# A change to a kernel

A Trainium2 kernel in Tile. Each change is traced through the code before it is run; then its result is given, and at the end why.

## The inputs

From the reference program:

~~~python
D_MODEL = 1024
BATCH = 1
SEQ = 256
DEPTH = 2
CHUNK = 64
Q_BLOCK = 128
NORM_EPS = 1e-6
RWKV_HEADS = 8
RWKV_HEAD_DIM = 64
RWKV_WIDTH = RWKV_HEADS * RWKV_HEAD_DIM
DECAY_LORA = 64
ICLR_LORA = 64
GATE_LORA = 128
DECAY_SCALE = math.exp(-0.5)
LNX_EPS = 64e-5
MLA_HEADS = 8
Q_LORA = 384
KV_LORA = 256
QK_NOPE = 64
QK_ROPE = 32
V_HEAD = 64
ROPE_THETA = 10000.0
D_FF = 2816
N_EXPERTS = 8
TOP_K = 2
D_FF_EXPERT = 3584
N_DENSE = (DEPTH + 1) // 2
N_MOE = DEPTH // 2
SHIFT_SIZES = (RWKV_WIDTH, RWKV_WIDTH, RWKV_WIDTH, DECAY_LORA, ICLR_LORA, GATE_LORA)
REST_SIZES = (Q_LORA, KV_LORA, QK_ROPE, D_MODEL, D_MODEL)
SHIFT_WIDTH = sum(SHIFT_SIZES)
IN_WIDTH = SHIFT_WIDTH + sum(REST_SIZES)
kernel_name = 'hybrid_rwkv7_mla_moe_adaln_block'
~~~

The reference program's inputs, by name, type and shape:

~~~text
x: float32 [1, 256, 1024]
c: float32 [1, 1024]
positions: int32 [1, 256]
ada_w: float32 [2, 2, 1024, 3072]
ada_b: float32 [2, 2, 3072]
norm_mix: float32 [2, 1024]
norm_ffn: float32 [2, 1024]
norm_final: float32 [1024]
w_in: float32 [2, 1024, 4512]
tshift_mu: float32 [2, 1792]
w0: float32 [2, 512]
w_up: float32 [2, 64, 512]
a0: float32 [2, 512]
a_up: float32 [2, 64, 512]
g_up: float32 [2, 128, 512]
k_k: float32 [2, 512]
k_a: float32 [2, 512]
r_k: float32 [2, 8, 64]
lnx_g: float32 [2, 512]
lnx_b: float32 [2, 512]
rwkv_out: float32 [2, 512, 1024]
q_norm: float32 [2, 384]
w_qb: float32 [2, 384, 768]
kv_norm: float32 [2, 256]
w_kvb: float32 [2, 256, 1024]
mla_out: float32 [2, 512, 1024]
w_o: float32 [2, 1024, 1024]
ffn_w1: float32 [1, 1024, 2816]
ffn_w3: float32 [1, 1024, 2816]
ffn_w2: float32 [1, 2816, 1024]
router_w: float32 [1, 1024, 8]
router_b: float32 [1, 8]
moe_w1: float32 [1, 8, 1024, 3584]
moe_w3: float32 [1, 8, 1024, 3584]
moe_w2: float32 [1, 8, 3584, 1024]
~~~

## The kernel

This version passes the check below. Parts that the changes do not touch are left out, as marked.

~~~python
import math
from contextlib import ExitStack
import numpy as np
import concourse.bass as bass
import concourse.tile as tile
from concourse import mybir
from concourse._compat import with_exitstack
import concourse._compat as _compat
def _warn_once_fixed(msg, *args, **kwargs):
    kwargs.pop("level", None)
_compat.warn_once_per_call_stack = _warn_once_fixed
_compat.log.warn_once_per_call_stack = _warn_once_fixed
# ... lines 13 to 21 left out
OP = mybir.AluOpType
# ... lines 23 to 25 left out
D = 1024
T = 256
KB = D // 128
RW = 512
NE = 8
DFF = 2816
DFE = 3584
EPS = 1e-6
LNX_EPS = 64e-5
DECAY_SCALE = math.exp(-0.5)
QK_SCALE = 96 ** -0.5
CAP = 128
def _consts():
# ... lines 39 to 60 left out
    late = {}
# ... lines 62 to 74 left out
(CST, _off0), (CST2, _off1) = _consts()
# ... lines 76 to 91 left out
PRM_OFF["norm_final"] = (_o, 8)
# ... lines 93 to 95 left out
def _pack_params(inp):
    cols = np.empty((128, NPRM), np.float32)
    def put(key, v):
        o, w = PRM_OFF[key]
        cols[:, o:o + w] = np.asarray(v).reshape(w, 128).T
    for l in range(2):
        for n, _ in _PRM:
            put((n, l), inp[n][l])
        for s in range(2):
            put(("ada_b", l, s), inp["ada_b"][l, s])
    put("norm_final", inp["norm_final"])
    put("c", inp["c"][0])
    return cols
class Stream:
    def __init__(self, k, pool, name, raw, bufs, piece, pbufs, ahead, ppool=None, more=()):
        self.k, self.pool, self.ppool, self.name = k, pool, ppool or pool, name
        self.raw, self.bufs, self.piece, self.pbufs, self.ahead = raw, bufs, piece, pbufs, ahead
        self.more = more
        self.tiles, self.units, self.loaded, self.split, self.pos = [], [], 0, 0, 0
    def add(self, key, ap, n, piece=None, rep=None, whole=False):
        piece = n if whole else piece or self.piece
        r = len(self.tiles)
        self.tiles.append([ap, n, None])
        for o in range(0, n, piece):
            self.units.append([key, r, o, min(piece, n - o), rep, whole, None])
        return -(-n // piece)
    def load(self, upto):
        while self.loaded < min(upto, len(self.tiles)):
            t = self.tiles[self.loaded]
            k = self.loaded - self.bufs
            if 0 <= k < len(self.more):
                raw = self.more[k]()
            else:
                raw = self.pool.tile([128, self.raw], F32, name=self.name + "r", tag=self.name + "r", bufs=self.bufs)
            dst = raw[:, :t[1]]
            if len(t[0].shape) == 3:
                dst = dst.rearrange("p (a b) -> p a b", a=t[0].shape[1])
            self.k.nc.sync.dma_start(dst, t[0])
            t[2] = raw
            self.loaded += 1
    def used(self, u):
        if u + 1 == len(self.units) or self.units[u + 1][1] > self.units[u][1]:
            r, b, m = self.units[u][1], self.bufs, len(self.more)
            self.load(r + 1 + b + m if r < b else max(2 * b + m, r + 1 + b))
    def splits(self, upto):
        nc = self.k.nc
        while self.split < min(upto, len(self.units)):
            u = self.units[self.split]
            _, r, o, n, rep, whole, _ = u
            self.load(r + 1)
            if not whole:
                src = self.tiles[r][2][:, o:o + n]
                hi = self.ppool.tile([128, self.piece], F32R, name=self.name + "h", tag=self.name + "h", bufs=self.pbufs)
                lo = self.ppool.tile([128, self.piece], F32R, name=self.name + "l", tag=self.name + "l", bufs=self.pbufs)
                if rep:
                    n *= 4
                    src = src.rearrange("p (a b) -> p a b", b=rep).unsqueeze(2).to_broadcast([128, n // (4 * rep), 4, rep])
                    self.k.split(hi[:, :n].rearrange("p (a r b) -> p a r b", r=4, b=rep),
                                 lo[:, :n].rearrange("p (a r b) -> p a r b", r=4, b=rep), src)
# ... lines 155 to 183 left out
class K:
    def __init__(self, ctx, tc, I, out, dbg):
        self.ctx, self.tc, self.nc, self.I, self.out = ctx, tc, tc.nc, I, out
        self.dbg = dbg or {}
    def c(self, name):
        i, o, w = CST_OFF[name]
        return (self.cst2 if i else self.cst)[:, o:o + w]
    def p(self, *key):
        o, w = PRM_OFF[key if len(key) > 1 else key[0]]
        return self.prm[:, o:o + w]
# ... lines 194 to 196 left out
    def split(self, hi, lo, src):
        self.nc.scalar.activation(hi, src, AF.Copy)
        self.nc.vector.tensor_sub(lo, src, hi.bitcast(F32))
# ... lines 200 to 204 left out
    def rsqrt(self, src, n, eps, scale=1.0):
# ... lines 206 to 210 left out
        v.tensor_scalar(m, src, scale, eps, op0=OP.mult, op1=OP.add)
# ... lines 212 to 214 left out
        for _ in range(3):
# ... lines 216 to 219 left out
    def pg(self, name):
        return self.psg.tile([128, 512], F32, name=name, tag="pg")
# ... lines 222 to 232 left out
        ps = self.pg("ada")
# ... lines 234 to 255 left out
    def ada_aside(self, l, s, ch):
        eng = self.nc.gpsimd if ADA_POOL else self.nc.vector
        mod = self.mods[l, s]
        acc = self.ws.pool.tile([128, 512], F32, name="adaT", tag="adaT", bufs=1)
        for t in range(4):
            rv = self.ws.take(("ada", l, s, ch), 2)
# ... lines 262 to 267 left out
            self.ws.taken()
            if t < 3:
                yield 0.0
        def end():
            pc = self.pc("adac")
            for q in range(4):
                self.nc.tensor.matmul(pc[:, q:q + 1], acc[:, q * 128:q * 128 + 128], self.c("one"),
                                      start=q == 0, stop=q == 3, skip_group_check=True)
            self.nc.vector.tensor_add(mod[:, ch * 4:ch * 4 + 4], pc[:, :4],
                                      self.p("ada_b", l, s)[:, ch * 4:ch * 4 + 4])
        self.later.append(end)
        yield 0.4
    def late(self, n=None):
        for f in self.later[:n]:
            f()
        del self.later[:n]
    def square(self, kb, sq=None, direct=2):
        nc = self.nc
        if kb == 0 and self.sums is None:
            self.sums = self.pg("rms")
        sv = self.sums[:, :4].rearrange("p (a b) -> p a b", a=2)
        v, act = nc.vector, nc.scalar
        if kb == 0:
            self.sq = self.work.tile([128, T], F32, name="sqs", tag="sqs", bufs=1)
            act.activation(self.sq, self.xT[:, kb, :], AF.Square)
            return
        if sq is None:
            sq = self.work.tile([128, T], F32, name="sq", tag="sq", bufs=3)
        act.activation(sq, self.xT[:, kb, :], AF.Square)
        if kb < KB - direct:
            v.tensor_add(self.sq, self.sq, sq)
            if kb < KB - direct - 1:
                return
            sq = self.sq
        def end():
            for tt in range(2):
                nc.tensor.matmul(sv[:, tt, :], sq[:, tt * 128:tt * 128 + 128], self.c("c1024"),
                                 start=kb < KB - direct and tt == 0, stop=kb == KB - 1, skip_group_check=True)
        self.later.append(end)
    def scale(self):
        self.late()
        sv = self.sums[:, :4].rearrange("p (a b) -> p a b", a=2)
        self.sums = None
# ... lines 311 to 314 left out
        for tt in range(2):
# ... lines 316 to 318 left out
    def modulated(self, mod, gname, l, rb, kbs, h):
# ... lines 320 to 325 left out
        for kb in kbs:
            u = self.work.tile([128, T], F32, name="hu", tag="sq", bufs=3)
            hi, lo = h[0][kb], h[1][kb]
# ... lines 329 to 338 left out
        for _ in gen:
# ... lines 340 to 342 left out
    def plan(self, key, ap, nkb, ncol, piece=512):
# ... lines 344 to 349 left out
        ps = ps.rearrange("p (a t) -> p a t", a=2)
# ... lines 351 to 361 left out
    def setup(self):
        nc, ctx, tc, I = self.nc, self.ctx, self.tc, self.I
        self.keep = ctx.enter_context(tc.tile_pool(name="keep", bufs=1))
        self.small = ctx.enter_context(tc.tile_pool(name="small", bufs=2))
        self.work = ctx.enter_context(tc.tile_pool(name="work", bufs=2))
        self.psg = ctx.enter_context(tc.tile_pool(name="psg", bufs=2, space=PSUM))
        self.dram = ctx.enter_context(tc.tile_pool(name="dram", bufs=2, space=DRAM))
        self.mods, self.later, self.sums = {}, [], None
        self.prm = self.keep.tile([128, NPRM], F32, name="prm")
        nc.sync.dma_start(self.prm, I["prm"])
        self.xT = self.keep.tile([128, KB, T], F32, name="xT")
        self.cst = self.keep.tile([128, CST.shape[1]], F32, name="cst")
        pos = self.keep.tile([128, 2], I32, name="pos")
# ... lines 375 to 381 left out
        with tc.tile_pool(name="angle", bufs=1, side="right") as w:
# ... lines 383 to 388 left out
        for tt in range(2):
# ... lines 390 to 411 left out
    def mix_plan(self, l):
        I, w = self.I, self.I["w_in"][l]
# ... lines 414 to 469 left out
    def mix(self, l, order):
        nc, tc = self.nc, self.tc
        with ExitStack() as st:
# ... lines 473 to 475 left out
            self.rp = st.enter_context(tc.tile_pool(name=f"rp{l}", bufs=1, reuse_waits="tile"))
            self.pc = self.pr_
            self.sta = ExitStack()
            self.ra = self.sta.enter_context(tc.tile_pool(name=f"ra{l}", bufs=1, reuse_waits="tile"))
# ... lines 480 to 483 left out
            now, need = 0.0, None
            while dense or chains:
                ready = [c for c in chains if c[1] is None or c[1] in self.done]
                first = min(ready, key=lambda c: c[0], default=None)
# ... lines 488 to 510 left out
    def dense(self, l, st, order):
        nc, tc, I = self.nc, self.tc, self.I
# ... lines 513 to 527 left out
            def f(ps):
                if c == 0:
                    self.pk, self.ksq = self.e4("pk"), self.e4("ksq")
                for b in range(2):
                    j = 2 * c + b
                    shifted(self.pk[:, j, :], ps[:, b, :], 4 + j)
                    act.activation(self.ksq[:, j, :], self.pk[:, j, :], AF.Square, scale=self.p("k_k", l)[:, j:j + 1])
                if c:
                    self.done.add("k")
            return f
        def ev_r(c):
            def f(ps):
                if c == 0:
                    self.pr = self.e4("pr")
                for b in range(2):
                    shifted(self.pr[:, 2 * c + b, :], ps[:, b, :], 2 * c + b)
                if c:
                    self.done.add("r")
            return f
        def ev_v(c):
            def f(ps):
                if c == 0:
                    self.pv = self.rp.tile([128, 4, T], F32, name="pv")
                for b in range(2):
                    shifted(self.pv[:, 2 * c + b, :], ps[:, b, :], 8 + 2 * c + b)
                if c:
                    self.done.add("v")
            return f
        def onto(c):
            mod = self.mods[l, 0]
            def f(ps):
                if c == 0:
                    hg = self.hg = self.small.tile([128, 8], F32, name="hg", tag="hg")
                    v.tensor_scalar(hg, mod[:, 16:24], 0.5, None, op0=OP.mult)
                for b in range(2):
                    kb = 2 * c + b
                    v.scalar_tensor_tensor(self.xT[:, kb, :], ps[:, b, :], self.hg[:, kb:kb + 1], self.xT[:, kb, :],
                                           op0=OP.mult, op1=OP.add)
                    self.square(kb)
                if l == 1:
                    self.route(c)
# ... lines 569 to 571 left out
            def f(ps):
                t = gates[x, c] = gp[0].tile([128, 2, T], F32, name="g" + x, tag="g" + x, bufs=4)
                act.activation(t, ps, AF.Tanh, scale=0.5)
            return f
        def gated(x, c):
            def f(ps):
                g = gates[x, c]
                v.scalar_tensor_tensor(g, g, 1.0, ps, op0=OP.add, op1=OP.mult)
                if c not in merged:
                    merged[c] = g
                    return
                v.tensor_add(g, g, merged[c])
                if not mhl[0]:
                    self.halves(mhl)
                for b in range(2):
                    self.split(mhl[0][2 * c + b], mhl[1][2 * c + b], g[:, b, :])
            return f
        def make(n):
# ... lines 590 to 601 left out
            if n in ("ka", "qa0", "qa1", "kr"):
                if not lr:
                    lr.append(ExitStack())
                    self.lr = lr[0].enter_context(tc.tile_pool(name=f"lr{l}", bufs=1, side="right", reuse_waits="tile"))
# ... lines 606 to 620 left out
        for n, units in order:
            if n == "!scale":
                rs = self.scale()
            elif n == "!spread":
                rb = self.spread(rs)
# ... lines 626 to 629 left out
            elif n == "!kr":
                rs = self.rsqrt(self.ssv[:, :, :, 0], 4, EPS)
# ... lines 632 to 634 left out
            elif n == "!mp":
                yield "beside"
                self.mp = st.enter_context(tc.tile_pool(name=f"mp{l}", bufs=1, reuse_waits="tile"))
                self.done.add("mp")
            elif n == "!gates":
# ... lines 640 to 642 left out
                gp.append(gst.enter_context(tc.tile_pool(name=f"gp{l}", bufs=1, side="right", reuse_waits="tile")))
# ... lines 644 to 671 left out
    def rwkv(self, l):
        nc, I = self.nc, self.I
        v, act, pe = nc.vector, nc.scalar, nc.tensor
        ra, rp, e4 = self.ra, self.rp, self.e4
        ident = self.c("ident")
        def flat(t):
# ... lines 678 to 703 left out
        for tt in range(2):
# ... lines 705 to 735 left out
        pk, sq = self.pk, self.ksq
        ps = self.pr_("hn")
        sv = ps[:, :16].rearrange("p (a h) -> p a h", a=2)
        b8 = self.c("bones8").rearrange("p (j h) -> p j h", j=4)
        for tt in range(2):
# ... lines 741 to 743 left out
        rs = self.rsqrt(ps[:, :16], 16, 1e-12).rearrange("p (a h) -> p a h", a=2)
# ... lines 745 to 750 left out
        kk = e4("kk")
# ... lines 752 to 768 left out
        v.scalar_tensor_tensor(ta, ta, 1.0, kk, op0=OP.add, op1=OP.mult)
# ... lines 770 to 835 left out
        ps = self.pr_("Y0")
# ... lines 837 to 851 left out
        ps = self.pr_("M0")
# ... lines 853 to 859 left out
        ps = self.pr_("Y1")
# ... lines 861 to 868 left out
        ps = self.pr_("T21")
# ... lines 870 to 886 left out
        for tt in range(2):
# ... lines 888 to 945 left out
            rs = self.rsqrt(yss, 8, LNX_EPS, 1.0 / 64)
# ... lines 947 to 962 left out
    def beside(self, l):
# ... lines 964 to 967 left out
        ident, pv, sg = self.c("ident"), self.pv, self.sg
        def flat(t):
            return t.rearrange("p j t -> p (j t)")
        act.activation(sg, sg, AF.Tanh, scale=0.5)
# ... lines 972 to 1013 left out
    def lowrank(self, l, n, his, los):
# ... lines 1015 to 1027 left out
        def f(ps):
            g = self.p(gname, l)
            for b in range(b0, b0 + nb):
                x = ps[:, b - b0, :]
                sq = self.work.tile([128, T], F32, name="msq", tag="sq", bufs=3)
                act.activation(sq, x, AF.Square)
                act.activation(dst[:, 0, b, :], x, AF.Copy, scale=g[:, b:b + 1])
                v.scalar_tensor_tensor(dst[:, 1, b, :], x, g[:, b:b + 1], dst[:, 0, b, :].bitcast(F32),
                                       op0=OP.mult, op1=OP.subtract)
                def end(b=b, sq=sq):
                    for tt in range(2):
                        pe.matmul(self.ssv[:, w, tt, :], sq[:, tt * 128:tt * 128 + 128], self.c(cn),
                                  start=n == "ka" and b == 0 and tt == 0, stop=b == last, skip_group_check=True)
                self.later.append(end)
        return self.proj((l, n), his, los, f, **(dict(ncol=128, per=4) if n == "qa1" else {}))
    def keys(self, l, ch):
        nc, mp, rs = self.nc, self.mp, self.rsk
# ... lines 1045 to 1048 left out
        ps = [self.pj_("kv") for _ in range(2)]
        for kb in range(2):
# ... lines 1051 to 1055 left out
            if kb:
                for tt in range(2):
                    p4 = ps[tt].rearrange("p (h d) -> p h d", h=4)
                    nc.scalar.activation(self.k4[:, tt, ch * 4:ch * 4 + 4, 0:64], p4[:, :, 0:64], AF.Copy,
                                         scale=rs[:, 2 + tt:3 + tt])
# ... lines 1061 to 1063 left out
    def queries(self, l, ch):
        if ch == 0:
            self.q = self.mp.tile([128, 2, 768], F32, name="q")
        ps = self.pj_("pj").rearrange("p (a t) -> p a t", a=2)
        for kb in range(3):
# ... lines 1069 to 1073 left out
            if kb == 2:
                for tt in range(2):
                    self.nc.scalar.activation(self.q[:, tt, ch * 256:(ch + 1) * 256], ps[:, tt, :], AF.Copy,
                                              scale=self.rsk[:, tt:tt + 1])
            yield 6 * MM
    def attend(self, l):
        nc, I = self.nc, self.I
        v, act, pe = nc.vector, nc.scalar, nc.tensor
        ident = self.c("ident")
        yield "mp"
        mp, kr = self.mp, self.kr
        ps = self.pa_("krT")
        for tt in range(2):
# ... lines 1087 to 1111 left out
        es, eTs, qk = {}, {}, {}
# ... lines 1113 to 1116 left out
        def turn(hp):
            out = []
            for src, n in ((k4, "kT"), (q4, "qT")):
                ps = self.pa_("qkT")
                for a in range(2):
                    for tt in range(2):
                        pe.transpose(ps[0:96, (a * 2 + tt) * 128:(a * 2 + tt + 1) * 128], src[:, tt, hp * 2 + a, :], ident)
                dst = both[n][hp % 2]
                dv = dst[0:96].rearrange("p a t -> p (a t)")
                if n == "qT":
                    act.activation(dv, ps[0:96], AF.Copy)
                else:
                    v.tensor_copy(dv, ps[0:96])
                out.append(dst)
            qk[hp] = out
        def scores(hp, tt):
# ... lines 1133 to 1141 left out
            rs = self.small.tile([128, 2], F32, name="rsum", tag="rsum")
# ... lines 1143 to 1148 left out
        def turned(hp, tt):
            nt = tt + 1
            pt = self.pa_("pT")
            for a in range(2):
                for kt in range(nt):
                    i = a * nt + kt
                    pe.transpose(pt[:, i * 128:i * 128 + 128], es[hp, tt][:, a, kt * 128:kt * 128 + 128], ident)
            eT = eTs[hp, tt] = mp.tile([128, 4, 128], F32, name="eT", tag="eT", bufs=2)
            act.activation(eT[:, :2 * nt, :].rearrange("p i q -> p (i q)"), pt[:, :256 * nt], AF.Copy)
# ... lines 1158 to 1184 left out
    def ffn_plan(self):
        I = self.I
        nfb = DFF // 128
        def ada(tiles):
            for key, ap, n, kw in tiles:
                self.ws.add(key, ap, n, **kw)
        ada(self.ada_plan(0, 1, 4))
        steps = [t for x in AFTER for t in self.ada_plan(*x)]
        for fb in range(nfb + 1):
            for w in ("ffn_w1", "ffn_w3", "ffn_w2"):
                if w == "ffn_w2":
                    if fb:
                        self.ws.add((w, fb - 1), I[w][(fb - 1) * 128:fb * 128, :], 1024, 512)
                elif fb < nfb:
                    self.ws.add((w, fb), I[w][fb], 1024, 512)
                if self.ffn_step(fb, w):
                    ada([steps.pop(0)])
    def ffn_step(self, fb, w):
        return 2 <= fb < 16 and w != "ffn_w2"
    def ffn(self):
        nc, tc = self.nc, self.tc
# ... lines 1206 to 1217 stand in the diff
            fp = st.enter_context(tc.tile_pool(name="fp", bufs=2))
            acc = [psa.tile([128, 2, T], F32, name=f"acc{i}") for i in range(4)]
            self.pc = lambda name: psh.tile([128, 2, T], F32, name="psh")[:, 0, :]
            for i, _ in enumerate(self.aside(self.ada(0, 1, 4))):
                if i == 1:
                    rs = self.scale()
            rb = self.spread(rs)
            his, los = h = [], []
            for _ in self.modulated(mod, "norm_ffn", 0, rb, range(KB), h):
                pass
            behind = None
            ada = self.aside(x for a in AFTER for x in self.ada(*a))
            for fb in range(nfb + 1):
                if fb < nfb:
                    ps = psh.tile([128, 2, T], F32, name="psh")
                    for i, w in enumerate(("ffn_w1", "ffn_w3")):
                        for k0 in (0, 4):
                            whi, wlo = self.ws.take((w, fb), 4)
                            for k in range(4):
                                kb = k0 + k
                                self.mm3(ps[:, i, :], whi[:, k, :], wlo[:, k, :], his[kb], los[kb],
                                         start=kb == 0 and i == 0, stop=kb == KB - 1)
                        if self.ffn_step(fb, w):
                            next(ada)
                if behind:
                    ahi, alo = behind
                    for b0 in (0, 4):
                        whi, wlo = self.ws.take(("ffn_w2", fb - 1), 4)
# ... lines 1246 to 1249 left out
                if fb < nfb:
# ... lines 1251 to 1256 left out
                    self.split(ahi, alo, a)
                    behind = ahi, alo
            self.late()
            for kb in range(KB):
                v.scalar_tensor_tensor(self.xT[:, kb, :], acc[kb // 2][:, kb % 2, :], mod[:, 16 + kb:17 + kb],
                                       self.xT[:, kb, :], op0=OP.mult, op1=OP.add)
                self.square(kb)
        self.dump("x2_0", self.xT)
    def route_begin(self, st, l):
        nc, tc = self.nc, self.tc
        mod = self.mods[l, 1]
# ... lines 1268 to 1274 stand in the diff
        nc.vector.scalar_tensor_tensor(self.gs, mod[:, 8:16], 1.0, self.p("norm_ffn", l), op0=OP.add, op1=OP.mult)
        self.sb = pool.tile([128, 8], F32, name="sb")
        ps = self.pg("sb")[:, :8]
        for kb in range(KB):
            nc.tensor.matmul(ps, mod[:, kb:kb + 1].to_broadcast([128, 128]), rw[:, kb, :], start=kb == 0, stop=kb == KB - 1)
        nc.vector.tensor_add(self.sb, ps, rb)
        self.lT = self.pr_("lgT")[0:8, :T]
    def route(self, c):
        v, act, pe = self.nc.vector, self.nc.scalar, self.nc.tensor
        x = [self.xg.tile([128, 2, T], F32R, name=f"xg{i}", tag=f"xg{i}") for i in range(2)]
        for b in range(2):
            kb = 2 * c + b
            act.activation(x[0][:, b, :], self.xT[:, kb, :], AF.Copy, scale=self.gs[:, kb:kb + 1])
            v.scalar_tensor_tensor(x[1][:, b, :], self.xT[:, kb, :], self.gs[:, kb:kb + 1], x[0][:, b, :].bitcast(F32),
                                   op0=OP.mult, op1=OP.subtract)
        def logits():
            for b in range(2):
                kb = 2 * c + b
                for i in range(4):
                    pe.matmul(self.lT, self.rs2[i // 2][:, kb, :], x[i % 2][:, b, :], start=kb == 0 and i == 0,
                              stop=kb == KB - 1 and i == 3)
        def turn():
            for i in range(2):
                pt = self.pa_("xgT").rearrange("p (t b d) -> p t b d", t=2, b=2)
                for tt in range(2):
                    for b in range(2):
                        pe.transpose(pt[:, tt, b, :], x[i][:, b, tt * 128:tt * 128 + 128].bitcast(F32), self.c("ident"))
                dst = self.ht[i][:, :, c * 256:c * 256 + 256].rearrange("p t (b d) -> p t b d", b=2)
                if i and c < 3:
                    v.tensor_copy(dst, pt)
                else:
                    act.activation(dst, pt, AF.Copy)
        self.later += [logits, turn]
    def route_end(self):
        self.lgT = self.work.tile([128, T], F32, name="lgT", tag="sq", bufs=3)[0:8]
        self.nc.scalar.activation(self.lgT, self.lT, AF.Copy)
    def moe(self, l):
        nc, tc, I = self.nc, self.tc, self.I
# ... lines 1313 to 1320 stand in the diff
        ws.load(ws.bufs + len(ws.more))
        ws.splits(4)
        ps = self.pg("lg")
        lv = ps[:, :16].rearrange("p (a e) -> p a e", a=2)
        for tt in range(2):
            pe.transpose(lv[:, tt, :], self.lgT[:, tt * 128:tt * 128 + 128], self.c("ident")[0:8, 0:8])
        rs = self.scale()
        self.rs = [mk.tile([128, 2], F32R, name=f"rs{i}") for i in range(2)]
        def t28(name):
            return mk.tile([128, 2, 8], F32, name=name)
        def t21(name):
            return mk.tile([128, 2, 1], F32, name=name)
        lg, w, rank, ind = t28("lg"), t28("lw"), t28("rank"), t28("ind")
        for tt in range(2):
            v.scalar_tensor_tensor(lg[:, tt, :], lv[:, tt, :], rs[:, tt:tt + 1], self.sb, op0=OP.mult, op1=OP.add)
        self.split(*self.rs, rs)
        self.dump("lg", lg)
        cmp, eq = (self.work.tile([128, T], F32, name=n, tag="sq", bufs=3)[:, :128]
                   .rearrange("p (a b c) -> p a b c", a=2, b=8) for n in ("cmp", "eq"))
        mine, other = (x.to_broadcast([128, 2, 8, 8]) for x in (lg.unsqueeze(3), lg.unsqueeze(2)))
        v.tensor_tensor(eq, other, mine, op=OP.is_equal)
        v.tensor_tensor(cmp, other, mine, op=OP.is_gt)
        v.tensor_mul(eq, eq, self.c("first").rearrange("p (a b) -> p a b", a=8).unsqueeze(1).to_broadcast([128, 2, 8, 8]))
        v.tensor_add(cmp, cmp, eq)
        v.tensor_reduce(rank, cmp, axis=AX.X, op=OP.add)
        v.tensor_scalar(ind, rank, 2.0, None, op0=OP.is_lt)
        ps = self.pg("pos")
# ... lines 1348 to 1350 left out
        pos = t28("place")
        v.tensor_copy(pos.rearrange("p a e -> p (a e)"), ps[:, :16])
        comb = t28("comb")
        mxc = mk.tile([1, 1], I32, name="mxc")
        def weights():
            d, p1, p2 = t21("d"), t21("p1"), t21("p2")
            ohs, ms = [], []
            for r in range(2):
                m, oh = t21(f"m{r}"), t28(f"oh{r}")
                v.tensor_scalar(oh, rank, float(r), None, op0=OP.is_equal)
                v.tensor_mul(w, oh, lg)
                v.tensor_reduce(m, w, axis=AX.X, op=OP.add)
                ohs.append(oh)
                ms.append(m)
# ... lines 1365 to 1369 left out
            v.tensor_mul(comb, ohs[0], p1.to_broadcast([128, 2, 8]))
            v.tensor_mul(w, ohs[1], p2.to_broadcast([128, 2, 8]))
            v.tensor_add(comb, comb, w)
            self.dump("comb", comb)
            over = mk.tile([1, 8], F32, name="over")
            ps = self.pg("cnt")
            pe.matmul(ps[0:32, 0:8], self.c("ones")[:, 0:32], ind[:, 0, :], start=True, stop=False)
            pe.matmul(ps[0:32, 0:8], self.c("ones")[:, 0:32], ind[:, 1, :], start=False, stop=True)
            v.tensor_copy(over, ps[0:1, 0:8])
            v.tensor_reduce(mxc, over, axis=AX.X, op=OP.max)
        self.later.append(weights)
        self.comb, self.ind, self.pos, self.gate2, self.shift2 = comb, ind, pos, mod[:, 16:24], mod[:, 0:8]
# ... lines 1382 to 1443 stand in the diff
        seq = [(e, f) for e in range(NE) for f in range(nf)]
        for x, y in zip(seq + [None], [None] + seq):
            if x:
                e, f = x
                for w in ("moe_w1", "moe_w3"):
                    for k0 in (0, 4):
                        ws.add((w, e, f), I[w][e, k0 * 128:k0 * 128 + 512, f * 512:f * 512 + 512]
                               .rearrange("(k p) n -> p k n", p=128), 2048)
            if y:
                e, f = y
                for k0 in (0, 2):
                    r = f * 512 + k0 * 128
                    ap = I["moe_w2"][e, r:r + 256, :]
                    if y == seq[-1]:
# ... lines 1458 to 1464 stand in the diff
        def up(e, f, hg, wsl, behind):
            i = e % 2
            hps = []
            for w in ("moe_w1", "moe_w3"):
                if behind and w == "moe_w3":
                    behind[2] = turned(behind[2])
                ps = self.pshh.tile([128, 512], F32, name="ph", tag="p" + w)
                for k0 in range(0, 8, 2):
# ... lines 1473 to 1478 stand in the diff
                                 start=kb == 0, stop=kb == 7)
                hps.append(ps)
            a = self.ex.tile([128, 512], F32, name="ea", tag="ea", bufs=1)
            act.activation(a, hps[0], AF.Silu)
            v.scalar_tensor_tensor(a, a, wsl[:, i:i + 1], hps[1], op0=OP.mult, op1=OP.mult)
            return a
        def turned(a):
            pt = self.pg("aT")
            for k in range(4):
                pe.transpose(pt[:, k * 128:k * 128 + 128], a[:, k * 128:k * 128 + 128], self.c("ident"))
            ahi = self.ex.tile([128, 512], F32R, name="eahi", tag="eahi", bufs=1)
            alo = self.ex.tile([128, 512], F32R, name="ealo", tag="ealo", bufs=1)
            self.split(ahi, alo, pt)
            return ahi, alo
        def down(e, f, aT, py, selT, then=None):
            ahi, alo = aT
            ends, last = f == nf - 1, e == NE - 1 and f == nf - 1
            for p in range(4):
                whi, wlo = ws.take(("moe_w2", e, f), 2)
                for j in range(2):
                    c, kk = (p // 2, p % 2 * 2 + j) if last else (j, p)
                    self.mm3(py[c], ahi[:, kk * 128:kk * 128 + 128], alo[:, kk * 128:kk * 128 + 128],
                             whi[:, j, :], wlo[:, j, :], start=f == 0 and kk == 0, stop=ends and kk == 3)
                if then and p == 0:
                    then[2] = turned(then[2])
                if ends and p == 1:
                    y = self.ef("ey").rearrange("p (i c n) -> p i c n", i=2, c=2)
                if last and p == 1:
# ... lines 1507 to 1542 stand in the diff
                a = up(e, f, hg, wsl, behind)
                now = [e, f, a, py, selT]
                if behind:
# ... lines 1546 to 1552 stand in the diff
        g = self.p("norm_final")
        ps = [self.psy.tile([128, 512], F32, name=f"py{c}", tag=f"py{c}") for c in range(2)]
        ps += [self.pg("fo") for _ in range(2)]
        for kb in range(KB):
            o = self.es.tile([128, 2048], F32, name="er", tag="er", bufs=10)[:, :T]
            act.activation(o, self.xT[:, kb, :], AF.Copy, scale=g[:, kb:kb + 1])
            for tt in range(2):
                pe.transpose(ps[2 * (kb // 4) + tt][:, kb % 4 * 128:kb % 4 * 128 + 128], o[:, tt * 128:tt * 128 + 128], self.c("ident"))
        rs = self.scale()
        for q in range(2):
            for tt in range(2):
                o = self.es.tile([128, 2048], F32, name="er", tag="er", bufs=10)[:, :512]
                if tt:
                    v.tensor_scalar(o, ps[2 * q + tt], rs[:, tt:tt + 1], None, op0=OP.mult)
                else:
                    act.activation(o, ps[2 * q + tt], AF.Copy, scale=rs[:, tt:tt + 1])
                (nc.sync, nc.scalar)[tt].dma_start(self.out[tt * 128:tt * 128 + 128, q * 512:q * 512 + 512], o)
    def run(self, stop=None):
        tc = self.tc
        self.setup()
        self.hx = self.ctx.enter_context(tc.tile_pool(name="hx", bufs=1, side="right"))
        with ExitStack() as st:
            wp = st.enter_context(tc.tile_pool(name="wp", bufs=2))
            self.ws = Stream(self, wp, "w", 1024, 5, 512, 4, 3)
            orders = [self.mix_plan(0)]
            self.ffn_plan()
            orders.append(self.mix_plan(1))
            sq = [], []
            self.halves(sq)
            for kb in range(KB):
                self.square(kb, sq[1][kb].bitcast(F32), 0)
# ... lines 1584 to 1592 left out
def tile_kernel(ctx: ExitStack, tc: tile.TileContext, I, out, dbg=None, stop=None):
    K(ctx, tc, I, out, dbg).run(stop)
def tiled(w, n):
    L, kk, nn = w.shape
    return np.ascontiguousarray(w.reshape(L, kk // 128, 128, nn // n, n).transpose(0, 3, 2, 1, 4)).reshape(
        L, nn // n, 128, kk // 128 * n)
def layout(inputs):
# ... lines 1600 to 1602 left out
    first = [1536, 512, 768, 0, 256, 1024, 1280, 2176, 1792]
# ... lines 1604 to 1634 left out
def kernel(**inputs):
# ... lines 1636 to 1639 left out
    I = {k: nc.dram_tensor(f"in_{k}_dram", a.shape, mybir.dt.from_np(a.dtype), kind="ExternalInput").ap()
# ... lines 1641 to 1646 left out
~~~

## The check

Each version is built for the chip and then run in the instruction-level simulator with its race detector on. The run must end, and the outputs must be finite and agree with the reference within bounds. A version can fail by a data race, a semaphore race, a deadlock, NaN or inf, wrong values, a read of memory that it has not written, or a refusal by the build. The simulator fills memory that was never written with NaN and refuses most reads of bytes that still belong to an earlier tile. Tile gives a tile its slot at its first write; tiles of one tag take their slots in the order in which the code first writes them, while other ready work may be reordered; a deadlock over slots is found when the kernel is built.

## Change 1, to the kernel above

~~~diff
--- before.py
+++ after.py
@@ -1206,12 +1206,6 @@
         v, act = nc.vector, nc.scalar
         mod = self.mods[0, 1]
         nfb = DFF // 128
-        I = self.I
-        self.cst2 = self.keep.tile([128, CST2.shape[1]], F32, name="cst2")
-        nc.gpsimd.dma_start(self.cst2, I["cst2"])
-        self.router = self.keep.tile([128, 8, 8], F32, name="rw"), self.keep.tile([128, 8], F32, name="rb")
-        nc.gpsimd.dma_start(self.router[0], I["router_w"].rearrange("(k p) e -> p k e", p=128))
-        nc.gpsimd.dma_start(self.router[1], I["router_b"].partition_broadcast(128))
         with ExitStack() as st:
             psa = st.enter_context(tc.tile_pool(name="psacc", bufs=1, space=PSUM))
             psh = st.enter_context(tc.tile_pool(name="psh", bufs=2, space=PSUM))
@@ -1268,7 +1262,11 @@
         pool = self.ctx.enter_context(tc.tile_pool(name="ht", bufs=1, side="right", reuse_waits="tile"))
         self.xg = st.enter_context(tc.tile_pool(name="xg", bufs=1, side="right", reuse_waits="tile"))
         self.ht = [pool.tile([128, 2, D], F32R, name=f"ht{i}") for i in range(2)]
-        rw, rb = self.router
+        self.cst2 = pool.tile([128, CST2.shape[1]], F32, name="cst2")
+        rw, rb = pool.tile([128, 8, 8], F32, name="rw"), pool.tile([128, 8], F32, name="rb")
+        nc.sync.dma_start(rw, self.I["router_w"].rearrange("(k p) e -> p k e", p=128))
+        nc.sync.dma_start(rb, self.I["router_b"].partition_broadcast(128))
+        nc.sync.dma_start(self.cst2, self.I["cst2"])
         self.rs2 = [self.xg.tile([128, 8, 8], F32R, name=f"rw{i}") for i in range(2)]
         self.split(*self.rs2, rw)
         self.gs = pool.tile([128, 8], F32, name="gs1")
@@ -1313,8 +1311,8 @@
         v, act, pe = nc.vector, nc.scalar, nc.tensor
         mod = self.mods[l, 1]
         st = self.ctx
-        mk, ex, ef, es, eq = (st.enter_context(tc.tile_pool(name=n, bufs=1, reuse_waits="tile"))
-                              for n in ("mk", "ex", "ef", "es", "eq"))
+        ef, ex, eq, es, mk = (st.enter_context(tc.tile_pool(name=n, bufs=1, reuse_waits="tile"))
+                              for n in ("ef", "ex", "eq", "es", "mk"))
         self.ex, self.es, self.eq = ex, es, eq
         self.ef = lambda tag: ef.tile([128, 2 * D], F32R, name=tag, tag=tag)
         ws = self.expert_stream([lambda tag=tag: self.ef(tag).bitcast(F32) for tag in ("hg0", "hg1", "ey")])
@@ -1382,62 +1380,73 @@
         with ExitStack() as s2:
             self.pshh = s2.enter_context(tc.tile_pool(name="pshh", bufs=2, space=PSUM))
             self.psy = s2.enter_context(tc.tile_pool(name="psy", bufs=1, space=PSUM))
-            self.experts(self.c("slots"), ws)
+            self.experts(ws)
             cnt = nc.values_load(mxc, min_val=0, max_val=256)
             with tc.If(cnt > CAP):
-                slots2 = mk.tile([128, 128], F32, name="slots2")
-                v.tensor_scalar(slots2, self.c("slots"), float(CAP), None, op0=OP.add)
-                self.experts(slots2, self.expert_stream(), self.sums)
+                self.pos = t28("place2")
+                v.tensor_scalar(self.pos, pos, float(-CAP), None, op0=OP.add)
+                self.experts(self.expert_stream(), self.sums)
             self.final()
-    def tokens(self, e0, slots, first=False):
+    def tokens(self, e0, first=False):
         nc = self.nc
         v, act, pe = nc.vector, nc.scalar, nc.tensor
         ident = self.c("ident")
         sel = self.ex.tile([128, 2, 2, 128], F32R, name="sel", tag="sel")
         selT = self.ex.tile([128, 2, T], F32R, name="selT", tag="selT", bufs=2)
         wsl = self.ex.tile([128, 2], F32, name="wsl", tag="wsl", bufs=2)
-        for i in range(2):
-            e = e0 + i
-            for tt in range(2):
-                v.tensor_scalar(sel[:, tt, i, :], slots, self.pos[:, tt, e:e + 1], self.ind[:, tt, e:e + 1],
-                                op0=OP.is_equal, op1=OP.mult)
-        ps = self.pg("rsS")[:, :T]
-        for n in range(4):
-            pe.matmul(ps, self.rs[n // 2][:, n % 2:n % 2 + 1].to_broadcast([128, 128]), sel[:, n % 2].rearrange("p e s -> p (e s)"),
-                      start=n == 0, stop=n == 3)
         rss = self.ex.tile([128, T], F32, name="rss", tag="rss")
-        v.tensor_copy(rss, ps)
         if e0 // 2 % 2:
             hg = [self.ef(f"hg{i}") for i in range(2)]
         else:
             hg = [self.hx.tile([128, KB, T], F32R, name=n, tag=n).rearrange("p k t -> p (k t)") for n in ("hhi", "hlo")]
         hg = [x.rearrange("p (k e s) -> p k e s", k=KB, e=2) for x in hg]
-        for kq in range(4):
-            ps = self.psy.tile([128, 512], F32, name="py0", tag=f"py{kq // 2}") if kq % 2 and first else self.pg("hg")
-            for k in range(2):
-                kb = 2 * kq + k
-                pk, shift = ps[:, k * T:k * T + T], self.shift2[:, kb:kb + 1]
-                for n in range(4):
-                    pe.matmul(pk, self.ht[n // 2][:, n % 2, kb * 128:kb * 128 + 128], sel[:, n % 2].rearrange("p e s -> p (e s)"),
-                              start=k == 0 and n == 0, stop=n == 3, skip_group_check=True)
-                hi, lo = (x[:, kb].rearrange("p e s -> p (e s)") for x in hg)
-                u = self.work.tile([128, T], F32, name="su", tag="sq", bufs=3)
-                v.tensor_mul(u, pk, rss)
-                act.activation(hi, u, AF.Identity, bias=shift, scale=1.0)
-                v.scalar_tensor_tensor(lo, u, shift, hi.bitcast(F32), op0=OP.add, op1=OP.subtract)
-        def back():
-            for i in range(2):
+        flat = [sel[:, tt].rearrange("p e s -> p (e s)") for tt in range(2)]
+        def find(i):
+            for tt in range(2):
                 e = e0 + i
-                ps = self.pg("selT")
-                for tt in range(2):
-                    pe.transpose(ps[:, tt * 128:tt * 128 + 128], sel[:, tt, i, :].bitcast(F32), ident)
-                v.tensor_copy(selT[:, i, :], ps[:, :T])
-                ps = self.pg("wsl")
-                for tt in range(2):
-                    pe.matmul(ps[:, 0:8], sel[:, tt, i, :].bitcast(F32), self.comb[:, tt, :], start=tt == 0, stop=tt == 1)
-                v.tensor_copy(wsl[:, i:i + 1], ps[:, e:e + 1])
-        self.later.append(back)
+                v.tensor_scalar(sel[:, tt, i, :], self.c("slots"), self.pos[:, tt, e:e + 1], self.ind[:, tt, e:e + 1],
+                                op0=OP.is_equal, op1=OP.mult)
+        def norm():
+            ps = self.pg("rsS")[:, :T]
+            for n in range(4):
+                pe.matmul(ps, self.rs[n // 2][:, n % 2:n % 2 + 1].to_broadcast([128, 128]), flat[n % 2], start=n == 0, stop=n == 3)
+            if first:
+                v.tensor_copy(rss, ps)
+            else:
+                act.activation(rss, ps, AF.Copy)
+        pk = [None]
+        def gather(kb):
+            if kb % 2 == 0:
+                pk[0] = self.psy.tile([128, 512], F32, name="py0", tag=f"py{kb // 4}") if kb // 2 % 2 and first else self.pg("hg")
+            ps, shift = pk[0][:, kb % 2 * T:kb % 2 * T + T], self.shift2[:, kb:kb + 1]
+            for n in range(4):
+                pe.matmul(ps, self.ht[n // 2][:, n % 2, kb * 128:kb * 128 + 128], flat[n % 2],
+                          start=kb % 2 == 0 and n == 0, stop=n == 3, skip_group_check=True)
+            hi, lo = (x[:, kb].rearrange("p e s -> p (e s)") for x in hg)
+            u = self.work.tile([128, T], F32, name="su", tag="sq", bufs=3)
+            v.tensor_mul(u, ps, rss)
+            act.activation(hi, u, AF.Identity, bias=shift, scale=1.0)
+            v.scalar_tensor_tensor(lo, u, shift, hi.bitcast(F32), op0=OP.add, op1=OP.subtract)
+        def back(i):
+            e = e0 + i
+            ps = self.pg("selT")
+            for tt in range(2):
+                pe.transpose(ps[:, tt * 128:tt * 128 + 128], sel[:, tt, i, :].bitcast(F32), ident)
+            act.activation(selT[:, i, :], ps[:, :T], AF.Copy)
+            ps = self.pg("wsl")
+            for tt in range(2):
+                pe.matmul(ps[:, 0:8], sel[:, tt, i, :].bitcast(F32), self.comb[:, tt, :], start=tt == 0, stop=tt == 1)
+            v.tensor_copy(wsl[:, i:i + 1], ps[:, e:e + 1])
+        self.todo += [lambda i=i: find(i) for i in range(2)] + [norm]
+        self.todo += [lambda kb=kb: gather(kb) for kb in range(KB)]
+        if first:
+            self.step(len(self.todo))
+        self.todo += [lambda i=i: back(i) for i in range(2)]
         return hg, selT, wsl
+    def step(self, n=1):
+        for f in self.todo[:n]:
+            f()
+        del self.todo[:n]
     def expert_stream(self, more=()):
         I, nf = self.I, DFE // 512
         ws = Stream(self, self.es, "e", 2048, 10, 1024, 4, 3, self.eq, more)
@@ -1458,7 +1467,7 @@
                         ap = I["moe_w2"][e, f * 512:f * 512 + 512, k0 * 256:k0 * 256 + 512]
                     ws.add(("moe_w2", e, f), ap.rearrange("(k p) n -> p k n", p=128), 2048)
         return ws
-    def experts(self, slots, ws, sums=None):
+    def experts(self, ws, sums=None):
         nc, tc, I = self.nc, self.tc, self.I
         v, act, pe = nc.vector, nc.scalar, nc.tensor
         nf = DFE // 512
@@ -1473,6 +1482,7 @@
                     whi, wlo = ws.take((w, e, f), 2)
                     if k0 == 4:
                         self.late()
+                    self.step()
                     for k in range(2):
                         kb = k0 + k
                         self.mm3(ps, hg[0][:, kb, i, :], hg[1][:, kb, i, :], whi[:, k, :], wlo[:, k, :],
@@ -1507,36 +1517,39 @@
                     self.split(y[:, 0, 0, :], y[:, 1, 0, :], py[0])
                 if last and p == 2:
                     back(e, 0, y, selT)
+                    back(e, 2, y, selT)
             if last:
                 self.split(y[:, 0, 1, :], y[:, 1, 1, :], py[1])
-                back(e, 1, y, selT)
+                back(e, 4, y, selT)
+                back(e, 6, y, selT)
+                self.late()
             elif ends:
                 for c in range(2):
-                    self.split(y[:, 0, c, :], y[:, 1, c, :], py[c])
-                for c in range(2):
-                    back(e, c, y, selT)
-        def back(e, c, y, selT):
-            for kk in range(4 * c, 4 * c + 4, 2):
-                ps = self.pg("sct").rearrange("p (a t) -> p a t", a=2)
-                for a in range(2):
-                    n = (kk + a) % 4 * 128
-                    for j in range(2):
-                        pe.matmul(ps[:, a, :], y[:, j, c, n:n + 128], selT[:, e % 2, :], start=a == 0 and j == 0, stop=j == 1,
-                                  skip_group_check=True)
+                    self.todo.append(lambda c=c: self.split(y[:, 0, c, :], y[:, 1, c, :], py[c]))
+                for kk in range(0, KB, 2):
+                    self.todo.append(lambda kk=kk: back(e, kk, y, selT))
+        def back(e, kk, y, selT):
+            ps = self.pg("sct").rearrange("p (a t) -> p a t", a=2)
+            for a in range(2):
+                n = (kk + a) % 4 * 128
+                for j in range(2):
+                    pe.matmul(ps[:, a, :], y[:, j, kk // 4, n:n + 128], selT[:, e % 2, :], start=a == 0 and j == 0, stop=j == 1,
+                              skip_group_check=True)
+            if e == NE - 1:
                 self.late()
-                for a in range(2):
-                    kb = kk + a
-                    v.scalar_tensor_tensor(self.xT[:, kb, :], ps[:, a, :], self.gate2[:, kb:kb + 1], self.xT[:, kb, :],
-                                           op0=OP.mult, op1=OP.add)
-                    if e == NE - 1:
-                        if kb == 0 and sums is None:
-                            self.sums = self.pshh.tile([128, 512], F32, name="ph", tag="pmoe_w1")
-                        self.square(kb)
-            if e < NE - 1 or c:
-                self.late()
-        behind, nxt = None, self.tokens(0, slots, True)
+            for a in range(2):
+                kb = kk + a
+                v.scalar_tensor_tensor(self.xT[:, kb, :], ps[:, a, :], self.gate2[:, kb:kb + 1], self.xT[:, kb, :],
+                                       op0=OP.mult, op1=OP.add)
+                if e == NE - 1:
+                    if kb == 0 and sums is None:
+                        self.sums = self.pshh.tile([128, 512], F32, name="ph", tag="pmoe_w1")
+                    self.square(kb)
+        self.todo = []
+        behind, nxt = None, self.tokens(0, True)
         for e in range(NE):
             if e % 2 == 0:
+                self.step(len(self.todo) if e else 0)
                 hg, selT, wsl = nxt
             py = [self.psy.tile([128, 512], F32, name=f"py{c}", tag=f"py{c}") for c in range(2)]
             for f in range(nf):
@@ -1546,7 +1559,7 @@
                     down(*behind, now if e == NE - 1 and f == nf - 1 else None)
                 behind = now
                 if e % 2 and f == nf - 4 and e < NE - 1:
-                    nxt = self.tokens(e + 1, slots)
+                    nxt = self.tokens(e + 1)
         down(*behind)
     def final(self):
         nc, v, act, pe = self.nc, self.nc.vector, self.nc.scalar, self.nc.tensor
~~~

### Trace

1. Inventory of the diff.
 - `ffn`: drops the `keep` tiles `cst2`, `rw`, `rb` and their three gpsimd DMAs.
 - `route_begin`: makes these three tiles in the right-side `ht` pool and loads them by `nc.sync`.
 - `moe` pools: same five names, new order on the left stack.
 - `moe` body: `experts` loses `slots`. The overflow branch writes a `place2` tile instead of `slots2`.
 - `tokens`: its work becomes closures `find`, `norm`, `gather`, `back` in `self.todo`. `back` used to go into `self.later`. Tags `sel`, `selT`, `wsl`, `rss`, `pg`, `py0`/`py1` are kept.
 - `up`: one `self.step()` per `ws.take`.
 - `down`/`back`: the splits of `py` and the four scatter pairs go into `todo`, except for the last expert.
 - `experts`: resets `todo`, and flushes it at each even expert after 0.

2. Constants and router. `self.cst2` is read through `c(name)` for the late names. The old code first wrote it in `ffn`, after layer 0's mix, so names that both layers' mixes use cannot lie there. `slots` and `first` are read in `moe` and `tokens`, after `route_begin`. `rw` is read by `self.split(*self.rs2, rw)`, after its DMA is issued in program order, and Tile adds the wait. The attributes `self.router[...]` disappear, and their one printed user, `rw, rb = self.router`, is replaced. HWDGE may carry a plain load and a broadcast source; the Trainium skill's DMA page requires gpsimd only for cast, accumulate and irregular transfers. No fault here.

3. Space. The bytes move from `keep`, which lives for the whole kernel, to `ht`, which starts later, so the sum of live bytes does not grow. `place2` is 64 bytes per partition against 512 for `slots2`. The pool order alters addresses, not the sum. Closed.

4. Overflow branch. `pos - CAP` compared with `slots` is the same test as `pos` against `slots + CAP`. `self.pos` is set before `tokens` reads it. Closed.

5. First trip of `tokens(0, True)`. `self.todo = []` comes first. The list gets two `find`, one `norm` and eight `gather`, 11 in all. `if first: self.step(len(self.todo))` runs all 11. Then `self.todo += [lambda i=i: back(i) for i in range(2)]` leaves two entries, back(0) and back(1). With e = 0, `self.step(len(self.todo) if e else 0)` runs none.

6. Question: does everything that back(0) reads exist when it runs? Its lines are `pe.transpose(... sel ...)`, then `pe.matmul(ps[:, 0:8], sel[:, tt, i, :].bitcast(F32), self.comb[:, tt, :], ...)`. `sel` was written by `find`. `self.comb` is the tile `comb = t28("comb")`, and its only writers are in `weights()`: `v.tensor_mul(comb, ohs[0], ...)` and `v.tensor_add(comb, comb, w)`. `weights` is not called there; `self.later.append(weights)` defers it to the next `self.late()`.

7. Where is that `late()`? The last one in `moe` before it is inside `rs = self.scale()`, which runs before the append, so it cannot run `weights`. After the append come `with ExitStack() as s2:`, two PSUM pools, and `self.experts(ws)`. In `tokens`, neither `find`, `norm` nor `gather` calls `late()`. `expert_stream` was built earlier. The next call on the path is in `up`: `if k0 == 4: self.late()`.

8. The loop of `up(0, 0, ...)` by hand, `behind` None, w = `moe_w1`:
 - k0 = 0: `ws.take`, no `late`, then `self.step()` runs back(0), which reads `comb[:, 0, :]` and `comb[:, 1, :]`.
 - k0 = 2: `self.step()` runs back(1), which reads `comb` again.
 - k0 = 4: `self.late()` runs `weights`, which writes `comb` for the first time.
 So both reads are emitted before the first write. In the old code `back` was appended to `later` behind `weights`, and one `late()` at k0 = 4 ran them in that order; the new list has lost that order.

9. Could an unseen line rescue it? `Stream.take` lies in left-out lines, but the explicit `late()` at k0 = 4 is the only printed one on this path. Tile takes dependencies from the emitted order: the matmul of back(0) has no earlier writer of `comb` to wait for, and the later `tensor_mul` becomes a write after a read. `mk.tile` gives only a symbolic tile, whose slot comes at its first write, so the read meets a tile with no data. It is a read of memory never written, independent of engine timing.

10. Remaining queue: middle trip. nf = 3584 // 512 = 7. For e = 0, `down` for f = 6 runs after `up(1, 0)` and appends two splits and four `back` pairs, 6 entries. `up(1, 1)` offers 8 steps, so all six are emitted before `down(1, 0)` first writes the new `py` tiles. With one buffer per `py` tag the new tiles wait for the splits' reads of the old ones, and that order holds.

11. Token prefetch. At e = 1, f = 3, `tokens(2)` adds 11 + 2 = 13 entries; `up(1, 4)` and `up(1, 5)` offer 16. `wsl` and `selT` are therefore written before e = 2 uses them. The previous pair's `selT` is still used by the scatter of e = 1 during `up(2, 1)`; two buffers cover this, since the next pair's `selT` is first written at e = 3, f = 4 or later.

12. PSUM tag `pg`, two buffers. A `gather` pair holds one bank over two steps, and `turned` can take one between `moe_w1` and `moe_w3`. With 3 entries before gather(0), g0 falls at the end of `moe_w1` and g1 at the start of `moe_w3`: the pair's bank plus `aT` makes two, and neither needs a third. Closed. `act.activation` reading PSUM into `selT` or `rss` in SBUF is legal for ScalarE.

13. Last expert. `back(e, 0..6)` run directly in `down`, each calls `self.late()` before its accumulation, and the added `self.late()` plus `scale()` in `final` flush the squares. `self.sums` is set at kb = 0. No fault found.

14. Weighing. The order of step 8 is fixed by Python and certain on every schedule: the first `back` closures read `comb` before `weights` writes it. The rest closes. The forecast is a read of never-written memory; the builder could conceivably report the slotless read as a refusal or a slot deadlock, and NaN would follow if the read were let through, but the unwritten read is the fault met first.

Verdict before the run: it reads memory that it has not written, or goes out of bounds (chance of passing: 5 in 100).

### Result

The version read memory that it had not written, or went out of bounds.

~~~text
RuntimeError: Attempt to read data for sbuf tensor comb_10161 (id: 1543) accessed memory that's potentially conflicting with
  - oT0_7954 (line 644, id: 1242)
~~~

## Trying a fix

Step 8 found this fault. The read tile `comb_10161` (id 1543) is `comb`, reached by `back(0)` before `weights` wrote it; the message shows its unwritten bytes still conflicting with the earlier tile `oT0_7954` (line 644, id 1242). `weights` must be emitted before any `back`.

~~~diff
--- before.py
+++ after.py
@@ -1442,4 +1442,5 @@
         if first:
             self.step(len(self.todo))
+            self.late()
         self.todo += [lambda i=i: back(i) for i in range(2)]
         return hg, selT, wsl
~~~

`late()` now emits `weights` after the eleven first closures and before both `back` closures are queued, so `comb` is written before each read. Its `cnt` tile takes a `pg` buffer whose earlier users are all emitted. In the overflow pass `later` is already empty, because the last expert flushes it. No bytes are added. The remaining risk is a second fault among the delayed closures or the new pool order. Chance of passing: 84 in 100.

The patched version passed the check.

The passing run confirms that emitting `weights` before the `back` closures suffices, and that the program around it builds and completes in the simulator; it was not run on a chip. The patch cures the fault. It gives up the deferral of `weights` to `up`'s k0 = 4, where it would stand among expert 0's matmuls. Another place to mend is `up`, with `self.late()` ahead of its first `self.step()`. The run does not show whether the overflow branch was taken.

## Why change 1 failed

Tile orders accesses as they are emitted, so a read emitted before its tile's first writer has nothing to wait for. The rule follows from the emitted order in the code, and the simulator's refusal of bytes that may belong to an earlier tile exposes the breach. In the kernel before the change, `back` stood in `self.later` behind `weights`, and one `late()` ran both in order.

A chip would be harmed (not run): `wsl` for experts 0 and 1 would come from leftover bytes and scale their outputs through `wsl[:, i:i + 1]`.

The trace in hindsight. Steps 6 to 8 decided it, and they hold. Step 14's aside that NaN would follow if the read were let through is not borne out: the message points to bytes that may still belong to `oT0`, so the read could have met that tile's leftovers. Step 9 left a doubt over the left-out `Stream.take`, and step 2 rested partly on the left-out names in `CST2`. The failing run settles step 9's doubt, and step 14's as well: the build gave a program, and the simulator refused the read.

The failing version was built, so its build found no deadlock over the slots that steps 10 to 12 count. Its run stopped at `comb`, ahead of the values that steps 10 to 13 concern. The patched version passed with the rest of the change in place, which agrees with those steps and with the space argument of step 3. It proves none of them alone, and step 4 is tested only if the overflow branch ran.

To carry over. When deferred closures are moved from one queue to another, check each tile that a moved closure reads: its writer may remain in the old queue, and the first drain of the new queue may come before the old one's.
